# A change to a kernel

A Trainium2 kernel in Tile. Each change is traced through the code before it is run; then its result is given, and at the end why.

## The reference

~~~python
import jax, jax.numpy as jnp
from jax import lax
import numpy as np
D_MODEL = 2048
BATCH = 1
SEQ = 256
DEPTH = 2
N_MIXERS = 2
ROPE_THETA = 500000.0
NORM_EPS = 1e-6
BLOCK = 128
POS_OFFSET_MAX = 1024
NEG_INF = -1e30
MLA_HEADS = 16
MLA_Q_RANK = 512
MLA_KV_RANK = 512
MLA_NOPE = 128
MLA_ROPE = 64
MLA_V = 128
MLA_WIDTH = MLA_HEADS * MLA_V
MLA_IN = MLA_Q_RANK + MLA_KV_RANK + MLA_ROPE + MLA_WIDTH
SWA_Q_HEADS = 32
SWA_KV_HEADS = 4
SWA_GROUP = SWA_Q_HEADS // SWA_KV_HEADS
SWA_HEAD_DIM = 64
SWA_WINDOW = 128
SWA_ROPE_DIM = SWA_HEAD_DIM // 4
SWA_WIDTH = SWA_Q_HEADS * SWA_HEAD_DIM
SWA_KV_WIDTH = SWA_KV_HEADS * SWA_HEAD_DIM
SWA_IN = SWA_WIDTH + 2 * SWA_KV_WIDTH + SWA_WIDTH
N_MLA = (DEPTH + 1) // 2
N_SWA = DEPTH // 2
kernel_name = "interleaved_mla_swa_sink_gated_trunk"
def rmsnorm(x, g):
    xf = x.astype(jnp.float32)
    y = xf * lax.rsqrt(jnp.mean(xf * xf, axis=-1, keepdims=True) + NORM_EPS)
    return (y * g.astype(jnp.float32)).astype(x.dtype)
def rope(x, positions, rot_dim):
    half = rot_dim // 2
    inv_freq = ROPE_THETA ** (-jnp.arange(0, rot_dim, 2, dtype=jnp.float32) / rot_dim)
    ang = positions.astype(jnp.float32)[..., None] * inv_freq
    cos = jnp.cos(ang)[:, :, None, :]
    sin = jnp.sin(ang)[:, :, None, :]
    xf = x.astype(jnp.float32)
    x1, x2, rest = xf[..., :half], xf[..., half:rot_dim], xf[..., rot_dim:]
    out = jnp.concatenate([x1 * cos - x2 * sin, x2 * cos + x1 * sin, rest], axis=-1)
    return out.astype(x.dtype)
def mla_causal_attention(q_nope, q_rope, k_nope, k_rope, v):
    B, S, H, _ = q_nope.shape
    nb = S // BLOCK
    scale = (MLA_NOPE + MLA_ROPE) ** -0.5
    key_idx = jnp.arange(S)
    def one_block(i):
        start = i * BLOCK
        qn = lax.dynamic_slice_in_dim(q_nope, start, BLOCK, axis=1)
        qr = lax.dynamic_slice_in_dim(q_rope, start, BLOCK, axis=1)
        s = (jnp.einsum('bqhd,bkhd->bhqk', qn, k_nope)
             + jnp.einsum('bqhr,bkr->bhqk', qr, k_rope)).astype(jnp.float32) * scale
        q_idx = start + jnp.arange(BLOCK)
        causal = key_idx[None, :] <= q_idx[:, None]
        s = jnp.where(causal, s, NEG_INF)
        p = jax.nn.softmax(s, axis=-1).astype(v.dtype)
        return jnp.einsum('bhqk,bkhd->bqhd', p, v)
    out = lax.map(one_block, jnp.arange(nb))
    return out.transpose(1, 0, 2, 3, 4).reshape(B, S, H * MLA_V)
def mla_mixer(h, positions, w_in, q_norm, w_uq, kv_norm, w_ukv):
    B, S, _ = h.shape
    proj = h @ w_in
    c_q, c_kv, k_rope, gate = jnp.split(
        proj, [MLA_Q_RANK, MLA_Q_RANK + MLA_KV_RANK, MLA_Q_RANK + MLA_KV_RANK + MLA_ROPE], axis=-1)
    q = (rmsnorm(c_q, q_norm) @ w_uq).reshape(B, S, MLA_HEADS, MLA_NOPE + MLA_ROPE)
    q_nope = q[..., :MLA_NOPE]
    q_rope = rope(q[..., MLA_NOPE:], positions, MLA_ROPE)
    kv = (rmsnorm(c_kv, kv_norm) @ w_ukv).reshape(B, S, MLA_HEADS, MLA_NOPE + MLA_V)
    k_nope, v = kv[..., :MLA_NOPE], kv[..., MLA_NOPE:]
    k_rope = rope(k_rope[:, :, None, :], positions, MLA_ROPE)[:, :, 0, :]
    y = mla_causal_attention(q_nope, q_rope, k_nope, k_rope, v)
    return y, gate
def swa_sink_attention(q, k, v, sinks):
    B, S, _, D = q.shape
    nb = S // BLOCK
    qb = q.reshape(B, nb, BLOCK, SWA_KV_HEADS, SWA_GROUP, D)
    def band(t):
        tb = t.reshape(B, nb, BLOCK, SWA_KV_HEADS, D)
        prev = jnp.concatenate([jnp.zeros_like(tb[:, :1]), tb[:, :-1]], axis=1)
        return jnp.concatenate([prev, tb], axis=2)
    kw, vw = band(k), band(v)
    s = jnp.einsum('bnqhgd,bnkhd->bnhgqk', qb, kw).astype(jnp.float32) * (D ** -0.5)
    blk = jnp.arange(nb)[:, None, None]
    qi = jnp.arange(BLOCK)[None, :, None]
    kk = jnp.arange(2 * BLOCK)[None, None, :]
    diff = qi + BLOCK - kk
    key_abs = blk * BLOCK - BLOCK + kk
    valid = (diff >= 0) & (diff < SWA_WINDOW) & (key_abs >= 0)
    s = jnp.where(valid[None, :, None, None], s, NEG_INF)
    sink = sinks.astype(jnp.float32).reshape(1, 1, SWA_KV_HEADS, SWA_GROUP, 1, 1)
    m = jnp.maximum(jnp.max(s, axis=-1, keepdims=True), sink)
    e = jnp.exp(s - m)
    p = e / (jnp.sum(e, axis=-1, keepdims=True) + jnp.exp(sink - m))
    o = jnp.einsum('bnhgqk,bnkhd->bnqhgd', p.astype(v.dtype), vw)
    return o.reshape(B, S, SWA_WIDTH)
def swa_mixer(h, positions, w_in, sinks):
    B, S, _ = h.shape
    proj = h @ w_in
    q, k, v, gate = jnp.split(
        proj, [SWA_WIDTH, SWA_WIDTH + SWA_KV_WIDTH, SWA_WIDTH + 2 * SWA_KV_WIDTH], axis=-1)
    q = rope(q.reshape(B, S, SWA_Q_HEADS, SWA_HEAD_DIM), positions, SWA_ROPE_DIM)
    k = rope(k.reshape(B, S, SWA_KV_HEADS, SWA_HEAD_DIM), positions, SWA_ROPE_DIM)
    v = v.reshape(B, S, SWA_KV_HEADS, SWA_HEAD_DIM)
    y = swa_sink_attention(q, k, v, sinks)
    return y, gate
def setup_inputs(seed: int = 0) -> dict:
    key = jax.random.key(seed)
    ks = jax.random.split(key, 16)
    f32 = jnp.float32
    def nrm(k, shape, fan_in):
        return jax.random.normal(k, shape, f32) * fan_in ** -0.5
    def gain(k, shape):
        return 1.0 + 0.05 * jax.random.normal(k, shape, f32)
    x = jax.random.normal(ks[0], (BATCH, SEQ, D_MODEL), f32)
    offset = jax.random.randint(ks[1], (BATCH, 1), 0, POS_OFFSET_MAX, dtype=jnp.int32)
    positions = offset + jnp.arange(SEQ, dtype=jnp.int32)[None, :]
    return {
        "x": x,
        "positions": positions,
        "layer_norm": gain(ks[2], (DEPTH, D_MODEL)),
        "mla_w_in": nrm(ks[3], (N_MLA, D_MODEL, MLA_IN), D_MODEL),
        "mla_q_norm": gain(ks[4], (N_MLA, MLA_Q_RANK)),
        "mla_w_uq": nrm(ks[5], (N_MLA, MLA_Q_RANK, MLA_HEADS * (MLA_NOPE + MLA_ROPE)), MLA_Q_RANK),
        "mla_kv_norm": gain(ks[6], (N_MLA, MLA_KV_RANK)),
        "mla_w_ukv": nrm(ks[7], (N_MLA, MLA_KV_RANK, MLA_HEADS * (MLA_NOPE + MLA_V)), MLA_KV_RANK),
        "mla_w_out": nrm(ks[8], (N_MLA, MLA_WIDTH, D_MODEL), MLA_WIDTH),
        "swa_w_in": nrm(ks[9], (N_SWA, D_MODEL, SWA_IN), D_MODEL),
        "swa_sinks": jax.random.normal(ks[10], (N_SWA, SWA_Q_HEADS), f32),
        "swa_w_out": nrm(ks[11], (N_SWA, SWA_WIDTH, D_MODEL), SWA_WIDTH),
        "final_norm": gain(ks[12], (D_MODEL,)),
    }
def reference(x, positions, layer_norm, mla_w_in, mla_q_norm, mla_w_uq, mla_kv_norm,
              mla_w_ukv, mla_w_out, swa_w_in, swa_sinks, swa_w_out, final_norm):
    for i in range(DEPTH):
        h = rmsnorm(x, layer_norm[i])
        j = i // N_MIXERS
        if i % N_MIXERS == 0:
            y, gate = mla_mixer(h, positions, mla_w_in[j], mla_q_norm[j], mla_w_uq[j],
                                mla_kv_norm[j], mla_w_ukv[j])
            w_out = mla_w_out[j]
        else:
            y, gate = swa_mixer(h, positions, swa_w_in[j], swa_sinks[j])
            w_out = swa_w_out[j]
        x = x + (y * jax.nn.silu(gate)) @ w_out
    return rmsnorm(x, final_norm)
_drawn_inputs = setup_inputs
def setup_inputs(seed=0):
    import zlib
    import numpy as np
    out = dict(_drawn_inputs(seed))
    spreads = {}
    factors = {'layer_norm': 3.381, 'mla_q_norm': 8.0, 'mla_kv_norm': 6.509, 'swa_sinks': 13.211}
    for name, (base, spread) in spreads.items():
        noise = np.random.default_rng([zlib.crc32(name.encode()), seed]).standard_normal(out[name].shape)
        drawn = base * np.exp(spread * noise) if base else spread * noise
        out[name] = __import__('jax').numpy.asarray(drawn.astype(out[name].dtype))
    for name, factor in factors.items():
        out[name] = (out[name] * factor).astype(out[name].dtype)
    return out
~~~

## The kernel

This version passes the check below. Parts that the changes do not touch are left out, as marked.

~~~python
import math
from collections import deque
from contextlib import ExitStack
from functools import partial
import concourse.bass as bass
import concourse.tile as tile
from concourse import mybir
from concourse._compat import with_exitstack
from concourse.masks import make_identity
F32 = mybir.dt.float32
F32R = mybir.dt.float32r
I32 = mybir.dt.int32
AF = mybir.ActivationFunctionType
ALU = mybir.AluOpType
PSUM = bass.MemoryType.PSUM
P = 128
D = 2048
S = 256
KC = D // P
EPS = 1e-6
THETA = 500000.0
NEG = -1e30
BIG = 3.0e38
HEADS = 16
NOPE, ROPE, VD = 128, 64, 128
RANK = 512
RC = RANK // P
MLA_SCALE = (NOPE + ROPE) ** -0.5
QH, KVH, HD = 32, 4, 64
SWA_SCALE = HD ** -0.5
SWA_ROT = HD // 4
SUB = 1024
XQ = 4
WARM = 2
MASK_MLA = [(i + 16) % 32 for i in range(32)]
MASK_SWA = [i + 8 if i < 8 else i - 8 if i < 16 else i for i in range(32)]
class Weights:
    def __init__(self, nc, pool, raw_bufs, sub_bufs, ahead_load, ahead_split):
        self.nc, self.pool = nc, pool
        self.raw_bufs, self.sub_bufs = raw_bufs, sub_bufs
        self.ahead_load, self.ahead_split = ahead_load, ahead_split
        self.pieces, self.raw = [], {}
        self.loaded = self.done = self.used = 0
        self.ready = deque()
    def add(self, ap, width, step=SUB, beside=0):
        for at in range(0, width, step):
            n = min(step, width - at)
            self.pieces.append((ap[:, at:at + n], n, beside))
    def load(self, upto):
        while self.loaded < min(upto, len(self.pieces)):
            ap, width, _ = self.pieces[self.loaded]
            t = self.pool.tile([P, width], F32, tag="wraw", name="wraw", bufs=self.raw_bufs)
            self.nc.sync.dma_start(out=t, in_=ap)
            self.raw[self.loaded] = t
            self.loaded += 1
    def split(self, upto):
        while self.done < min(upto, len(self.pieces)):
            self.load(self.done + 1 + self.ahead_load)
            src, (_, n, beside) = self.raw.pop(self.done), self.pieces[self.done]
            self.done += 1
            hi = self.pool.tile([P, n], F32R, tag="whi", name="whi", bufs=self.sub_bufs)
            lo = self.pool.tile([P, n], F32R, tag="wlo", name="wlo", bufs=self.sub_bufs)
            if beside:
                for i, t in enumerate((hi, lo)):
                    t = t.rearrange("p (k a c) -> p k a c", a=2, c=beside)
                    part = src[:, i * n // 2:(i + 1) * n // 2].rearrange("p (k c) -> p k c", c=beside)
                    self.nc.scalar.copy(out=t[:, :, 0, :], in_=part)
                    self.nc.vector.tensor_tensor(out=t[:, :, 1, :], in0=part, in1=t[:, :, 0, :].bitcast(F32),
                                                 op=ALU.subtract)
            else:
                self.nc.scalar.copy(out=hi, in_=src)
                self.nc.vector.tensor_tensor(out=lo, in0=src, in1=hi.bitcast(F32), op=ALU.subtract)
            self.ready.append((hi, lo))
    def next(self):
        self.split(self.used + 1 + self.ahead_split)
        self.used += 1
        return self.ready.popleft()
@with_exitstack
def trunk(ctx: ExitStack, tc: tile.TileContext, a: dict):
    nc = tc.nc
    mm, act, dve, pool = nc.tensor.matmul, nc.scalar, nc.vector, nc.gpsimd
    const = ctx.enter_context(tc.tile_pool(name="const", bufs=1))
    wpool = ctx.enter_context(tc.tile_pool(name="wpool", bufs=1))
    work = ctx.enter_context(tc.tile_pool(name="work", bufs=2))
    ps_p = ctx.enter_context(tc.tile_pool(name="ps_p", bufs=3, space=PSUM))
    ps_s = ctx.enter_context(tc.tile_pool(name="ps_s", bufs=2, space=PSUM))
    ps_t = ctx.enter_context(tc.tile_pool(name="ps_t", bufs=1, space=PSUM))
    ps_y = ctx.enter_context(tc.tile_pool(name="ps_y", bufs=1, space=PSUM))
    w = Weights(nc, wpool, raw_bufs=5, sub_bufs=4, ahead_load=3, ahead_split=2)
    w.add(a["w_c"][0], SUB, SUB // 2)
    for k in range(1, KC):
        w.add(a["w_c"][k], SUB)
    w.add(a["w_kr"], SUB, beside=ROPE)
    for g in range(HEADS // 2):
        uq, ukv = a["w_uq"][g], a["w_ukv"][g]
        keys, turns = (ukv[:, 0:1024], 1024), (uq[:, 1024:], 512)
        for ap, n in [(uq[:, 0:1024], 1024)] + ([turns, keys] if g == 0 else [keys, turns]) + [(ukv[:, 1024:], 1024)]:
            w.add(ap, n)
        for j in range(2):
            w.add(a["w_g0"][2 * g + j], D)
    for c in range(KC):
        w.add(a["w_o0"][c], D)
    for c in range(2):
        w.add(a["w_k1"][c], D)
    for c in range(2):
        w.add(a["w_v1"][c], D)
    for c in range(2):
        w.add(a["w_q1"][c], D)
    for c in range(KC):
        if c + 2 < KC:
            w.add(a["w_q1"][c + 2], D)
        w.add(a["w_g1"][c], D)
    for c in range(KC):
        w.add(a["w_o1"][c], D)
    first = const.tile([P, 1], F32, name="first")
    dve.memset(first, 0.0)
    act.activation(out=first, in_=first, func=AF.Sin)
    w.load(1)
    gains = const.tile([P, 3 * KC + 2 * RC], F32, name="gains")
    nc.sync.dma_start(out=gains, in_=a["gains"])
    g0, g1, gf = gains[:, 0:KC], gains[:, KC:2 * KC], gains[:, 2 * KC:3 * KC]
    gq, gkv = gains[:, 3 * KC:3 * KC + RC], gains[:, 3 * KC + RC:]
    x_t = [const.tile([P, XQ, S], F32, name=f"x{i}") for i in range(KC // XQ)]
    def xc(c):
        return x_t[c // XQ][:, c % XQ, :]
    for j in range(XQ):
        nc.sync.dma_start(out=xc(j), in_=a["x"][0][:, j, :])
        w.load(j + 2)
    freqs = const.tile([P, 4], F32, name="freqs")
    pos_i = work.tile([P, S], I32, tag="ro3", name="pos_i")
    sinks = const.tile([P, QH], F32, name="sinks")
    ident = const.tile([P, P], F32, name="ident")
    make_identity(nc, ident)
    fold = const.tile([P, P], F32, name="fold")
    pool.memset(fold, 0.0)
# ... lines 136 to 138 left out
    ones = const.tile([P, 2], F32, name="ones")
    pool.memset(ones, 1.0)
    mhalf = const.tile([P, 2], F32, name="mhalf")
    pool.memset(mhalf, -0.5)
    mask_c = const.tile([P, 2 * P], F32, name="mask_c")
    mask_w = const.tile([P, 2 * P], F32, name="mask_w")
# ... lines 145 to 151 left out
    hs = [const.tile([P, 2, S], F32R, name=f"hs{c}") for c in range(KC)]
    ys = [const.tile([P, 2, S], F32R, name=f"ys{c}") for c in range(KC)]
    def tiny(name, n=2, bufs=2):
        return work.tile([P, n], F32, tag=name, name=name, bufs=bufs)
    def split(dst, src):
        act.copy(out=dst[:, 0, :], in_=src)
        dve.tensor_tensor(out=dst[:, 1, :], in0=src, in1=dst[:, 0, :].bitcast(F32), op=ALU.subtract)
    def split_scaled(dst, src, col):
        act.activation(out=dst[:, 0, :], in_=src, func=AF.Copy, scale=col)
        dve.scalar_tensor_tensor(out=dst[:, 1, :], in0=src, scalar=col, in1=dst[:, 0, :].bitcast(F32),
                                 op0=ALU.mult, op1=ALU.subtract)
    class Squares:
        def __init__(self, name):
            self.acc = const.tile([P, S], F32, tag=name.rstrip("12"), name=name)
            self.n = 0
        def add(self, src):
            if self.n == 0:
                act.activation(out=self.acc, in_=src, func=AF.Square)
            else:
                t = work.tile([P, S], F32, tag="sq", name="sq", bufs=1)
                act.activation(out=t, in_=src, func=AF.Square)
                pool.tensor_tensor(out=self.acc, in0=self.acc, in1=t, op=ALU.add)
            self.n += 1
        def total(self, t):
            for i in range(2):
                mm(t[:, 2 * i:2 * i + 2], lhsT=self.acc[:, i * P:(i + 1) * P], rhs=ones, start=True, stop=True)
            return t.rearrange("p (i j) -> p i j", j=2)[:, :, 0]
    def rsqrt(name, tot, n, times=None):
        e = tiny("rs_e")
        if times is None:
            dve.tensor_scalar(out=e, in0=tot, scalar1=1.0 / n, scalar2=EPS, op0=ALU.mult, op1=ALU.add)
        else:
            dve.tensor_tensor(out=e, in0=tot, in1=times, op=ALU.mult)
            dve.tensor_tensor(out=e, in0=e, in1=times, op=ALU.mult)
            dve.tensor_scalar(out=e, in0=e, scalar1=1.0 / n, scalar2=EPS, op0=ALU.mult, op1=ALU.add)
        r = const.tile([P, 2], F32, name=name)
        pool.tensor_tensor(out=r, in0=e, in1=mhalf, op=ALU.pow)
        return r
    def row(name, col, t):
        for i in range(2):
            mm(t[:, i * P:(i + 1) * P], lhsT=col[:, i:i + 1].to_broadcast([P, P]), rhs=ident,
               start=True, stop=True)
        r = const.tile([P, S], F32, tag="sB" if name == "skB" else "rB", name=name)
        act.copy(out=r, in_=t)
        return r
    def proj(ps, lhs, rhs, first, last):
        wh, wl = lhs
        mm(ps, lhsT=wh, rhs=rhs[:, 0, :], start=first, stop=False)
        mm(ps, lhsT=wh, rhs=rhs[:, 1, :], start=False, stop=False)
        mm(ps, lhsT=wl, rhs=rhs[:, 0, :], start=False, stop=last)
    def slab(ps, half, src):
        hi, lo = w.next()
        k0 = half * (KC // 2)
        for k in range(k0, k0 + KC // 2):
            n = slice((k - k0) * P, (k - k0 + 1) * P)
            proj(ps[:, 0:S], (hi[:, n], lo[:, n]), src[k], k == 0, k == KC - 1)
    def bank(pool_, tag):
        return pool_.tile([P, 512], F32, tag=tag, name=tag)
# ... lines 210 to 212 left out
    MAGIC = 12582912.0
    def rope_tables(name, i, pos_f):
        ang = work.tile([P, S], F32, tag="ro1", name="rt_a")
        k = work.tile([P, S], F32, tag="ro2", name="rt_k")
# ... lines 217 to 222 left out
        sn = const.tile([P, S], F32, tag=f"sin_{name}", name=f"sin_{name}")
        cs = const.tile([P, S], F32, tag=f"cos_{name}", name=f"cos_{name}")
# ... lines 225 to 230 left out
    def rope(out, ps, cs, sn, mask):
        t1 = work.tile([P, S], F32, tag="ro1", name="ro1")
        t2 = work.tile([P, S], F32, tag="ro2", name="ro2")
        dve.tensor_tensor(out=t1, in0=ps, in1=cs, op=ALU.mult)
        dve.stream_shuffle(out=t2, in_=ps, mask=mask)
        dve.tensor_tensor(out=t2, in0=t2, in1=sn, op=ALU.mult)
        dve.tensor_tensor(out=out, in0=t1, in1=t2, op=ALU.add)
    def stack_pair(dst, src):
        for j, r in ((0, slice(0, 64)), (1, slice(64, 128))):
            o = slice(64, 128) if j == 0 else slice(0, 64)
            act.copy(out=dst[r, j, :], in_=src[r, :])
            dve.tensor_tensor(out=dst[o, j, :], in0=src[r, :], in1=dst[r, j, :].bitcast(F32), op=ALU.subtract)
    def stack_same(dhi, dlo, src, r):
        o = slice(64, 128) if r.start == 0 else slice(0, 64)
        act.copy(out=dhi[r, :], in_=src[r, :])
        act.copy(out=dhi[o, :], in_=src[r, :])
        dve.tensor_tensor(out=dlo[r, :], in0=src[r, :], in1=dhi[r, :].bitcast(F32), op=ALU.subtract)
        dve.tensor_tensor(out=dlo[o, :], in0=src[r, :], in1=dhi[r, :].bitcast(F32), op=ALU.subtract)
    def softmax(ps, j, nm, sm, mask, scale, sink):
        p = work.tile([P, 3 * P], F32, tag="p", name="p", bufs=3)
        for i in range(2):
            cols = slice(0, P) if i == 0 else slice(P, 3 * P)
            src = ps[:, 0:P] if i == 0 else ps[:, S:2 * S]
            m = mask
            if i == 0:
# ... lines 256 to 258 left out
            dve.tensor_tensor_reduce(out=p[:, cols], in0=src, in1=m,
                                     scale=scale if isinstance(scale, float) else scale[:, i:i + 1],
                                     scalar=BIG if sink is None else sink, op0=ALU.add, op1=ALU.min,
                                     accum_out=nm[:, c:c + 1])
            act.activation(out=p[:, cols], in_=p[:, cols], func=AF.Exp, scale=-1.0, bias=nm[:, c:c + 1],
                           accum_out=sm[:, c:c + 1])
        return p
    def normalise(p, ri, j):
        act.activation(out=p[:, 0:P], in_=p[:, 0:P], func=AF.Copy, scale=ri[:, j:j + 1])
        act.activation(out=p[:, P:], in_=p[:, P:], func=AF.Copy, scale=ri[:, 2 + j:3 + j])
    def turn(pair, both):
        t = ps_t.tile([P, 2, 512], F32, tag="pt", name="pt")
        for j, p in enumerate(pair):
            for i in range(2):
                nc.tensor.transpose(t[:, 0, j * S + i * P:j * S + (i + 1) * P], p[:, i * P:(i + 1) * P], ident)
            nc.tensor.transpose(t[:, 1, j * P:(j + 1) * P], p[:, 2 * P:3 * P], ident)
        t = t.rearrange("p b c -> p (b c)")
        n = (6 if both else 4) * P
        hi = work.tile([P, 6 * P], F32R, tag="pth", name="pth", bufs=1)
        lo = work.tile([P, 6 * P], F32R, tag="ptl", name="ptl", bufs=1)
        act.copy(out=hi[:, 0:n], in_=t[:, 0:n])
        dve.tensor_tensor(out=lo[:, 0:n], in0=t[:, 0:n], in1=hi[:, 0:n].bitcast(F32), op=ALU.subtract)
        if both:
            return hi, lo
        one = work.tile([P, 2 * P], F32, tag="pt1", name="pt1", bufs=1)
        act.copy(out=one, in_=t[:, n:6 * P])
        return hi, lo, one
    def silu(ps, rB):
        hx = work.tile([P, S], F32, tag="hx", name="hx", bufs=2)
        th = work.tile([P, S], F32, tag="th", name="th", bufs=1)
        out = work.tile([P, S], F32, tag="sg", name="sg", bufs=2)
        dve.scalar_tensor_tensor(out=hx, in0=ps, scalar=0.5, in1=rB, op0=ALU.mult, op1=ALU.mult)
        act.activation(out=th, in_=hx, func=AF.Tanh)
        dve.scalar_tensor_tensor(out=out, in0=th, scalar=1.0, in1=hx, op0=ALU.add, op1=ALU.mult)
        return out
    lat = {n: [const.tile([P, 2, S], F32R, tag=f"lat{n}{c}", name=f"c{n}{c}") for c in range(RC)] for n in "qk"}
    sq_x = Squares("sq_x")
    sq_c = {n: Squares(f"sq_{n}") for n in "qk"}
    banks = [bank(ps_p, "pp"), bank(ps_p, "pp"), bank(ps_s, "sc"), bank(ps_s, "sc")]
    acc = [banks[c // 2][:, c % 2 * S:(c % 2 + 1) * S] for c in range(2 * RC)]
    tables = {}
    def finish(c):
        n, i = ("q", c) if c < RC else ("k", c - RC)
        split_scaled(lat[n][i], acc[c], (gq if n == "q" else gkv)[:, i:i + 1])
        sq_c[n].add(acc[c])
    zero = ys[0]
    dve.memset(zero.bitcast(F32), 0.0)
    for n in range(WARM):
        for b in banks:
            mm(b, lhsT=zero[:, 0, 0:P], rhs=zero.rearrange("p a q -> p (a q)"), start=True, stop=n < WARM - 1)
    for k in range(KC):
        if k in (1, 3, 6):
            i = (1, 3, 6).index(k) + 1
            nc.sync.dma_start(out=x_t[i], in_=a["x"][i])
        if k == 3:
            nc.sync.dma_start(out=freqs, in_=a["freqs"])
            nc.sync.dma_start(out=pos_i, in_=a["pos"].partition_broadcast(P))
            nc.sync.dma_start(out=sinks, in_=a["sinks"].partition_broadcast(P))
        split_scaled(hs[k], xc(k), g0[:, k:k + 1])
        if k == 0:
            for half in range(2):
                hi, lo = w.next()
                for ws, x in ((hi, 0), (hi, 1), (lo, 0)):
                    for c in range(RC):
                        mm(acc[half * RC + c], lhsT=ws[:, c * P:(c + 1) * P], rhs=hs[0][:, x, :],
# ... lines 324 to 341 left out
        if k == 6:
            pos_f = const.tile([P, S], F32, name="pos_f")
# ... lines 344 to 353 left out
    krn = work.tile([P, S], F32, tag="yg", name="krn", bufs=2)
    act.copy(out=krn, in_=ps)
    krs = const.tile([P, 2, S], F32R, name="krs")
    def up(ps, hi, lo, src, at=0):
        for k in range(RC):
            n = slice(at + k * P, at + (k + 1) * P)
            proj(ps, (hi[:, n], lo[:, n]), src[k], k == 0, k == RC - 1)
    def mix(g, vt, pt, sgs):
        (vh, vl, v1), (pth, ptl, pt1) = vt, pt
        yp = bank(ps_y, "yp")
        vj, nj = [slice(j * VD, (j + 1) * VD) for j in range(2)], [slice(j * S, (j + 1) * S) for j in range(2)]
        for j in range(2):
            mm(yp[:, nj[j]], lhsT=vh[:, vj[j]], rhs=pth[:, nj[j]], start=j == 0, stop=False)
        for j in range(2):
            mm(yp[:, j * S + P:(j + 1) * S], lhsT=v1[:, vj[j]], rhs=pt1[:, j * P:(j + 1) * P], start=False, stop=False)
        for j in range(2):
            mm(yp[:, nj[j]], lhsT=vl[:, vj[j]], rhs=pth[:, nj[j]], start=False, stop=False)
            mm(yp[:, nj[j]], lhsT=vh[:, vj[j]], rhs=ptl[:, nj[j]], start=False, stop=j == 1)
        for j in range(2):
            n = slice(j * S, (j + 1) * S)
            yg = work.tile([P, S], F32, tag="yg", name="yg", bufs=2)
            dve.tensor_tensor(out=yg, in0=yp[:, n], in1=sgs[j], op=ALU.mult)
            split(ys[2 * g + j], yg)
    def ranks():
        t = bank(ps_y, "yp")
        tot = [q.total(t[:, 4 * i:4 * i + 4]) for i, q in enumerate((sq_x, sq_c["q"], sq_c["k"]))]
        r0 = rsqrt("r0", tot[0], D)
        sqc = rsqrt("sqc", tot[1], RANK, r0)
        nsq = const.tile([P, 2], F32, name="nsq")
# ... lines 383 to 385 left out
        sk = const.tile([P, 2], F32, name="sk")
# ... lines 387 to 391 left out
        mm(ps, lhsT=fold, rhs=krn, start=True, stop=True)
        kr = work.tile([P, S], F32, tag="ro3", name="ro3")
# ... lines 394 to 398 left out
        sc = bank(ps_s, "sc")
        o, t = sc[:, 0:S].rearrange("p (a q) -> p a q", a=2), slice(0, P)
        mm(o, lhsT=qs[:, j, t], rhs=krs[:, :, t], start=True, stop=False)
        mm(o, lhsT=qh[:, j, t], rhs=kk[:, j, :, t], start=False, stop=False)
        mm(o, lhsT=ql[:, j, t], rhs=kk[:, j, :, t], start=False, stop=True)
        o, t = sc[:, S:2 * S], slice(P, S)
        mm(o, lhsT=qs[:, j, t], rhs=krs[:, 0, :], start=True, stop=False)
        mm(o, lhsT=qs[:, j, t], rhs=krs[:, 1, :], start=False, stop=False)
        mm(o, lhsT=qh[:, j, t], rhs=kk[:, j, 0, :], start=False, stop=False)
        mm(o, lhsT=qh[:, j, t], rhs=kk[:, j, 1, :], start=False, stop=False)
        mm(o, lhsT=ql[:, j, t], rhs=kk[:, j, 0, :], start=False, stop=True)
        return softmax(sc, j, nm, sm, mask_c, nsq, None)
    def rope_parts(qs):
        ps = bank(ps_p, "pp")[:, 0:S]
        up(ps, *w.next(), lat["q"])
        qr = work.tile([P, S], F32, tag="ro3", name="ro3")
        rope(qr, ps, cos0, sin0, MASK_MLA)
        stack_pair(qs, qr)
    held = None
    for g in range(HEADS // 2):
        ps = bank(ps_p, "pp")
        hi, lo = w.next()
        for j in range(2):
            up(ps[:, j * S:(j + 1) * S], hi, lo, lat["q"], j * RC * P)
        qh = work.tile([P, 2, S], F32R, tag="qh", name="qh", bufs=1)
        ql = work.tile([P, 2, S], F32R, tag="ql", name="ql", bufs=1)
# ... lines 425 to 427 left out
        qs = work.tile([P, 2, S], F32R, tag="qs", name="qs")
# ... lines 429 to 432 left out
        hi, lo = w.next()
        for j in range(2):
            up(ps[:, j * S:(j + 1) * S], hi, lo, lat["k"], j * RC * P)
        kf = work.tile([P, 2, S], F32, tag="f2", name="kf", bufs=1)
        kk = work.tile([P, 2, 2, S], F32R, tag="kk", name="kk", bufs=1)
# ... lines 438 to 440 left out
        dve.tensor_tensor(out=kk[:, :, 1, :], in0=kf, in1=kk[:, :, 0, :].bitcast(F32), op=ALU.subtract)
        if held:
            pt = turn(held[1], False)
            rope_parts(qs)
        ps = bank(ps_p, "pp")
        hi, lo = w.next()
        for i in range(2):
            t = slice(i * P, (i + 1) * P)
            for k in range(RC):
                n = slice(k * S, (k + 1) * S)
                o = ps[:, i * S:(i + 1) * S]
                mm(o, lhsT=lat["k"][k][:, 0, t], rhs=hi[:, n], start=k == 0, stop=False)
                mm(o, lhsT=lat["k"][k][:, 0, t], rhs=lo[:, n], start=False, stop=False)
                mm(o, lhsT=lat["k"][k][:, 1, t], rhs=hi[:, n], start=False, stop=k == RC - 1)
        if held:
            mix(g - 1, held[0], pt, held[2])
        vh = work.tile([P, S], F32R, tag="vh", name="vh", bufs=1)
        vl = work.tile([P, S], F32R, tag="vl", name="vl", bufs=1)
        v1 = work.tile([P, S], F32, tag="v1", name="v1", bufs=1)
        act.activation(out=vh, in_=ps[:, 0:S], func=AF.Copy, scale=sk[:, 0:1])
        dve.scalar_tensor_tensor(out=vl, in0=ps[:, 0:S], scalar=sk[:, 0:1], in1=vh.bitcast(F32),
                                 op0=ALU.mult, op1=ALU.subtract)
        act.activation(out=v1, in_=ps[:, S:], func=AF.Copy, scale=sk[:, 1:2])
        pair, sgs = [], []
        for step in range(4):
            if step % 2 == 0:
                ps = bank(ps_p, "pp")
            if step == 3 and g == HEADS // 2 - 1:
                pt = turn(pair, False)
            slab(ps, step % 2, hs)
            if step % 2 == 1:
                sgs.append(silu(ps[:, 0:S], r0B))
            if step == 0:
                nm, sm, ri = tiny("nm", 4), tiny("sm", 4), tiny("ri", 4)
                for j in range(2):
                    pair.append(pair_scores(j, nm, sm, qh, ql, qs, kk))
                dve.reciprocal(out=ri, in_=sm)
                for j in range(2):
                    normalise(pair[j], ri, j)
        held = (vh, vl, v1), pair, sgs
    mix(HEADS // 2 - 1, held[0], pt, held[2])
    sq_x1 = Squares("sq_x1")
    for c in range(KC):
        ps = bank(ps_p, "pp")
        for half in range(2):
            slab(ps, half, ys)
        dve.tensor_tensor(out=xc(c), in0=ps[:, 0:S], in1=xc(c), op=ALU.add)
        split_scaled(hs[c], xc(c), g1[:, c:c + 1])
        sq_x1.add(xc(c))
    kps = []
    for c in range(2):
        ps = bank(ps_p, "pp")
        slab(ps, 0, hs)
        slab(ps, 1, hs)
        kps.append(ps)
    r1 = rsqrt("r1", sq_x1.total(bank(ps_y, "yp")[:, 0:4]), D)
    vs = [const.tile([P, KVH, 2, HD], F32R, tag=f"latq{i}", name=f"vs{i}") for i in range(2)]
    vps = [bank(ps_s, "sc")[:, 0:S] for _ in range(2)]
    for q in range(4):
        if q == 1:
            r1B = row("r1B", r1, bank(ps_y, "yp")[:, 0:S])
            cos1R = const.tile([P, S], F32, tag="cos_mla", name="cos1R")
            sin1R = const.tile([P, S], F32, tag="sin_mla", name="sin1R")
            dve.tensor_tensor(out=cos1R, in0=cos1, in1=r1B, op=ALU.mult)
            dve.tensor_tensor(out=sin1R, in0=sin1, in1=r1B, op=ALU.mult)
            k1s = [const.tile([P, 2, S], F32R, tag=f"latk{j}", name=f"k1s{j}") for j in range(KVH)]
            for c in range(2):
                kf1 = work.tile([P, S], F32, tag="ro3", name="ro3")
                rope(kf1, kps[c][:, 0:S], cos1R, sin1R, MASK_SWA)
                for j in range(2):
                    stack_same(k1s[2 * c + j][:, 0, :], k1s[2 * c + j][:, 1, :], kf1, slice(64 * j, 64 * (j + 1)))
        hi, lo = w.next()
        for i in range(2):
            t = slice(i * P, (i + 1) * P)
            for k in range(4):
                kk = 4 * q + k
                n = slice(k * S, (k + 1) * S)
                mm(vps[i], lhsT=hs[kk][:, 0, t], rhs=hi[:, n], start=kk == 0, stop=False)
                mm(vps[i], lhsT=hs[kk][:, 0, t], rhs=lo[:, n], start=False, stop=False)
                mm(vps[i], lhsT=hs[kk][:, 1, t], rhs=hi[:, n], start=False, stop=kk == KC - 1)
    for i in range(2):
        v = vps[i].rearrange("p (h d) -> p h d", d=HD)
        act.activation(out=vs[i][:, :, 0, :], in_=v, func=AF.Copy, scale=r1[:, i:i + 1])
        dve.scalar_tensor_tensor(out=vs[i][:, :, 1, :], in0=v, scalar=r1[:, i:i + 1],
                                 in1=vs[i][:, :, 0, :].bitcast(F32), op0=ALU.mult, op1=ALU.subtract)
    nsink = const.tile([P, QH], F32, name="nsink")
    dve.tensor_scalar(out=nsink, in0=sinks, scalar1=-1.0, scalar2=None, op0=ALU.mult)
    qs_of, sg_of, p_of, pt_of, y_of = {}, {}, {}, {}, {}
    def query(c):
        ps = bank(ps_p, "pp")
        slab(ps, 0, hs)
        yield
        slab(ps, 1, hs)
        qf = work.tile([P, S], F32, tag="ro3", name="ro3")
        rope(qf, ps[:, 0:S], cos1R, sin1R, MASK_SWA)
        qs_of[c] = work.tile([P, 2, S], F32R, tag="qs", name="qs", bufs=2)
        stack_pair(qs_of[c], qf)
        yield
    def gate(c):
        ps = bank(ps_p, "pp")
        slab(ps, 0, hs)
        yield
        slab(ps, 1, hs)
        sg_of[c] = silu(ps[:, 0:S], r1B)
        yield
    def scores(c):
        kv = 2 * c // (QH // KVH)
        nm, sm, ri = tiny("nm", 4), tiny("sm", 4), tiny("ri", 4)
        pair = []
        for j in range(2):
            sc = bank(ps_s, "sc")
            o, t = sc[:, 0:S].rearrange("p (a q) -> p a q", a=2), slice(0, P)
            mm(o, lhsT=qs_of[c][:, j, t], rhs=k1s[kv][:, :, t], start=True, stop=True)
            o, t = sc[:, S:2 * S], slice(P, S)
            mm(o, lhsT=qs_of[c][:, j, t], rhs=k1s[kv][:, 0, :], start=True, stop=False)
            mm(o, lhsT=qs_of[c][:, j, t], rhs=k1s[kv][:, 1, :], start=False, stop=True)
            h = 2 * c + j
            pair.append(softmax(sc, j, nm, sm, mask_w, -SWA_SCALE, nsink[:, h:h + 1]))
        e = tiny("es", 4)
        dve.tensor_tensor(out=e.rearrange("p (i j) -> p i j", j=2), in0=nm.rearrange("p (i j) -> p i j", j=2),
                          in1=sinks[:, 2 * c:2 * c + 2].rearrange("p (i j) -> p i j", i=1).to_broadcast([P, 2, 2]),
                          op=ALU.add)
        act.activation(out=e, in_=e, func=AF.Exp)
        dve.tensor_tensor(out=e, in0=e, in1=sm, op=ALU.add)
        dve.reciprocal(out=ri, in_=e)
        for j in range(2):
            normalise(pair[j], ri, j)
        p_of[c] = pair
    def values(c):
        kv = 2 * c // (QH // KVH)
        v0, v1 = (v[:, kv, :, :].rearrange("p a d -> p (a d)") for v in vs)
        pt = pt_of.pop(c)
        yp = bank(ps_y, "yp")
        late = yp.rearrange("p (j i q) -> p j i q", j=2, i=2)[:, :, 1, :]
        for n, p in enumerate(pt):
            for j in range(2):
                o = slice(j * S, (j + 1) * S)
                mm(yp[:, o], lhsT=v0, rhs=p[:, o], start=n == 0 and j == 0, stop=False)
        for n, p in enumerate(pt):
            mm(late, lhsT=v1, rhs=p[:, 4 * P:].rearrange("p (j q) -> p j q", j=2), start=False, stop=n == 1)
        t = work.tile([P, S], F32, tag="vh", name="fo", bufs=1)
        for j in range(2):
            act.copy(out=t[j * HD:(j + 1) * HD, :], in_=yp[(1 - j) * HD:(2 - j) * HD, j * S:(j + 1) * S])
        y = work.tile([P, S], F32, tag=("vl", "v1")[c % 2], name="y", bufs=1)
        for j in range(2):
            n = slice(j * HD, (j + 1) * HD)
            dve.tensor_tensor(out=y[n, :], in0=yp[n, j * S:(j + 1) * S], in1=t[n, :], op=ALU.add)
        y_of[c] = y
    def gated(c):
        yg = work.tile([P, S], F32, tag="yg", name="yg", bufs=2)
        dve.tensor_tensor(out=yg, in0=y_of.pop(c), in1=sg_of.pop(c), op=ALU.mult)
        split(ys[c], yg)
    for c in range(2):
        for _ in query(c):
            pass
        if c == 0:
            scores(0)
    ends = [gate(c) for c in range(KC)]
    for c in range(KC):
        if c + 2 < KC:
            q = query(c + 2)
            next(q)
        elif c + 1 < KC:
            next(ends[c])
        if c > 0:
            values(c - 1)
            gated(c - 1)
        pt_of[c] = turn(p_of.pop(c), True)
        if c + 1 < KC:
            scores(c + 1)
        if c + 2 < KC:
            next(q)
            next(ends[c])
            next(ends[c])
        elif c + 1 < KC:
            next(ends[c])
            next(ends[c + 1])
            next(ends[c + 1])
    sq_x2 = Squares("sq_x2")
    for c in range(KC - 2):
        ps = bank(ps_p, "pp")
        for half in range(2):
            slab(ps, half, ys)
            if c == 0 and half == 0:
                values(KC - 1)
                gated(KC - 1)
        dve.tensor_tensor(out=xc(c), in0=ps[:, 0:S], in1=xc(c), op=ALU.add)
        sq_x2.add(xc(c))
        dve.tensor_scalar(out=xc(c), in0=xc(c), scalar1=gf[:, c:c + 1], scalar2=None, op0=ALU.mult)
    tail = range(KC - 2, KC)
    last = {}
    for c in tail:
        last[c] = [w.next(), w.next()]
        ps = bank(ps_p, "pp")[:, 0:S]
        for k in range(KC):
            n = slice(k % (KC // 2) * P, (k % (KC // 2) + 1) * P)
            mm(ps, lhsT=last[c][k // (KC // 2)][1][:, n], rhs=ys[k][:, 0, :], start=k == 0, stop=k == KC - 1)
        dve.tensor_tensor(out=xc(c), in0=ps, in1=xc(c), op=ALU.add)
    def chunk(c, t):
        ps = bank(ps_p, "pp")[:, 0:S].rearrange("p (a q) -> p a q", a=2)
        for k in range(KC):
            n = slice(k % (KC // 2) * P, (k % (KC // 2) + 1) * P)
            mm(ps, lhsT=last[c][k // (KC // 2)][0][:, n], rhs=ys[k][:, :, t], start=k == 0, stop=k == KC - 1)
        xl = xc(c)[:, t]
        for n in range(2):
            dve.tensor_tensor(out=xl, in0=ps[:, n, :], in1=xl, op=ALU.add)
        sq = work.tile([P, P], F32, tag=("hx", "yg")[c % 2], name="sql", bufs=2)
        act.activation(out=sq, in_=xl, func=AF.Square)
        return sq
    def norm(t, parts):
        tot = bank(ps_y, "yp")[:, 0:2]
        parts = [sq_x2.acc[:, t]] + parts
        for n, p in enumerate(parts):
            mm(tot, lhsT=p, rhs=ones, start=n == 0, stop=n == len(parts) - 1)
        e, r2 = tiny("rs_e"), tiny("r2")
        act.activation(out=e, in_=tot, func=AF.Copy, scale=1.0 / D, bias=EPS)
        pool.tensor_tensor(out=r2, in0=e, in1=mhalf, op=ALU.pow)
        for c in tail:
            dve.tensor_scalar(out=xc(c)[:, t], in0=xc(c)[:, t], scalar1=gf[:, c:c + 1], scalar2=None, op0=ALU.mult)
        return r2
    def scaled(i, t, r2):
        r2B = bank(ps_s, "sc")[:, 0:P]
        mm(r2B, lhsT=r2[:, 0:1].to_broadcast([P, P]), rhs=ident, start=True, stop=True)
        r2B = r2B.rearrange("p (a q) -> p a q", a=1)
        for n in range(KC // XQ):
            for h in range(0, XQ, 2):
                o = x_t[n][:, h:h + 2, t]
                dve.tensor_tensor(out=o, in0=o, in1=r2B.to_broadcast([P, 2, P]), op=ALU.mult)
                if n == 0:
                    nc.sync.dma_start(out=a["out"][i, n][:, h:h + 2, :], in_=o)
            if n > 0:
                nc.sync.dma_start(out=a["out"][i, n], in_=x_t[n][:, :, t])
    t0, t1 = slice(0, P), slice(P, S)
    parts = [chunk(c, t0) for c in tail]
    sq = chunk(KC - 2, t1)
    r2 = norm(t0, parts)
    parts = [sq, chunk(KC - 1, t1)]
    scaled(0, t0, r2)
    scaled(1, t1, norm(t1, parts))
def _chunks(m):
    k, n = m.shape
    return m.reshape(k // P, P, n // P, P).transpose(2, 1, 0, 3).reshape(n // P, P, k)
def kernel(x, positions, layer_norm, mla_w_in, mla_q_norm, mla_w_uq, mla_kv_norm, mla_w_ukv,
           mla_w_out, swa_w_in, swa_sinks, swa_w_out, final_norm):
    import numpy as np
    import concourse.bacc as bacc
    from concourse.bass_utils import run_bass_kernel_spmd
    x, layer_norm, mla_w_in, mla_q_norm, mla_w_uq, mla_kv_norm, mla_w_ukv, mla_w_out, swa_w_in, \
        swa_sinks, swa_w_out, final_norm = (np.asarray(v) for v in (
            x, layer_norm, mla_w_in, mla_q_norm, mla_w_uq, mla_kv_norm, mla_w_ukv, mla_w_out,
            swa_w_in, swa_sinks, swa_w_out, final_norm))
    G = HEADS // 2
    perm = np.r_[0:16, 32:48, 16:32, 48:64]
    def cols(v):
        return v.reshape(-1, P).T
    def rank(m, n):
        return m.reshape(RC, P, G, n).transpose(2, 1, 0, 3)
    w_in = mla_w_in[0]
    uq = mla_w_uq[0].reshape(RANK, G, 2, NOPE + ROPE)
    ukv = mla_w_ukv[0].reshape(RANK, G, 2, NOPE + VD)
    nope = [rank(uq[:, :, j, :NOPE], NOPE).reshape(G, P, -1) for j in range(2)]
    rope_ = rank(uq[:, :, :, NOPE:][..., perm].reshape(RANK, G, 2 * ROPE), 2 * ROPE).reshape(G, P, -1)
    keys = [rank(ukv[:, :, j, :NOPE], NOPE).reshape(G, P, -1) for j in range(2)]
    vals = rank(ukv[:, :, :, NOPE:].reshape(RANK, G, 2 * VD), 2 * VD).reshape(G, P, -1)
    s_in = swa_w_in[0]
    kv_w = KVH * HD
# ... lines 707 to 709 left out
    for p in range(P):
# ... lines 711 to 713 left out
        if r < SWA_ROT:
            freqs[p, 2] = f1[r % 8]
            freqs[p, 3] = -1.0 if r < 8 else 1.0
    arrays = {
        "x": x[0].reshape(S, KC // XQ, XQ, P).transpose(1, 3, 2, 0),
        "pos": np.asarray(positions).reshape(1, S),
        "gains": np.concatenate([cols(layer_norm[0]), cols(layer_norm[1]), cols(final_norm),
                                 cols(mla_q_norm[0]), cols(mla_kv_norm[0])], axis=1),
        "sinks": swa_sinks[0].reshape(1, QH),
        "freqs": freqs,
        "w_c": w_in[:, :2 * RANK].reshape(KC, P, 2 * RANK),
        "w_kr": w_in[:, 2 * RANK:2 * RANK + ROPE][:, perm].reshape(KC, P, ROPE).transpose(1, 0, 2).reshape(P, -1),
        "w_g0": _chunks(w_in[:, 2 * RANK + ROPE:]),
        "w_uq": np.concatenate(nope + [rope_], axis=2),
        "w_ukv": np.concatenate(keys + [vals], axis=2),
        "w_o0": _chunks(mla_w_out[0]),
        "w_q1": _chunks(s_in[:, :D]),
        "w_k1": _chunks(s_in[:, D:D + kv_w]),
        "w_v1": s_in[:, D + kv_w:D + 2 * kv_w].reshape(2, KC // 2, P, kv_w).transpose(0, 2, 1, 3).reshape(2, P, -1),
        "w_g1": _chunks(s_in[:, D + 2 * kv_w:]),
        "w_o1": _chunks(swa_w_out[0]),
    }
    nc = bacc.Bacc("TRN2", target_bir_lowering=False, num_devices=1)
    ins, aps = {}, {}
    for name, v in arrays.items():
        v = np.ascontiguousarray(v)
        ins[f"in_{name}"] = v
        aps[name] = nc.dram_tensor(f"in_{name}", v.shape, mybir.dt.from_np(v.dtype), kind="ExternalInput").ap()
    aps["out"] = nc.dram_tensor("out_0", (2, KC // XQ, P, XQ, P), F32, kind="ExternalOutput").ap()
    with tile.TileContext(nc) as tc:
        trunk(tc, aps)
    r = run_bass_kernel_spmd(nc, [ins], core_ids=[0])
    got = r.results[0]["out_0"]
    return np.ascontiguousarray(got.transpose(0, 4, 1, 3, 2).reshape(1, S, D))
~~~

## The check

Each version is built for the chip and then run in the instruction-level simulator with its race detector on. The run must end, and the outputs must be finite and agree with the reference within bounds. A version can fail by a data race, a semaphore race, a deadlock, NaN or inf, wrong values, a read of memory that it has not written, or a refusal by the build. The simulator fills memory that was never written with NaN and refuses most reads of bytes that still belong to an earlier tile. Tile gives a tile its slot at its first write; tiles of one tag take their slots in the order in which the code first writes them, while other ready work may be reordered; a deadlock over slots is found when the kernel is built.

## Change 1, to the kernel above

~~~diff
--- before.py
+++ after.py
@@ -32,6 +32,7 @@
 SUB = 1024
 XQ = 4
 WARM = 2
+OFF = 16
 MASK_MLA = [(i + 16) % 32 for i in range(32)]
 MASK_SWA = [i + 8 if i < 8 else i - 8 if i < 16 else i for i in range(32)]
 class Weights:
@@ -106,10 +107,14 @@
         w.add(a["w_v1"][c], D)
     for c in range(2):
         w.add(a["w_q1"][c], D)
-    for c in range(KC):
+    w.add(a["w_g1"][0], D)
+    for c in range(KC - 1):
         if c + 2 < KC:
             w.add(a["w_q1"][c + 2], D)
-        w.add(a["w_g1"][c], D)
+        for g, half in ((c, 1), (c + 1, 0)):
+            if g > 0:
+                w.add(a["w_g1"][g][:, half * SUB:(half + 1) * SUB], SUB)
+    w.add(a["w_g1"][KC - 1][:, SUB:], SUB)
     for c in range(KC):
         w.add(a["w_o1"][c], D)
     first = const.tile([P, 1], F32, name="first")
@@ -274,8 +279,8 @@
             nc.tensor.transpose(t[:, 1, j * P:(j + 1) * P], p[:, 2 * P:3 * P], ident)
         t = t.rearrange("p b c -> p (b c)")
         n = (6 if both else 4) * P
-        hi = work.tile([P, 6 * P], F32R, tag="pth", name="pth", bufs=1)
-        lo = work.tile([P, 6 * P], F32R, tag="ptl", name="ptl", bufs=1)
+        at = 3 * OFF if both else 0
+        hi, lo = (work.tile([P, 6 * P + 4 * OFF], F32R, tag=n, name=n, bufs=1)[:, at:at + 6 * P] for n in ("pth", "ptl"))
         act.copy(out=hi[:, 0:n], in_=t[:, 0:n])
         dve.tensor_tensor(out=lo[:, 0:n], in0=t[:, 0:n], in1=hi[:, 0:n].bitcast(F32), op=ALU.subtract)
         if both:
@@ -291,7 +296,9 @@
         act.activation(out=th, in_=hx, func=AF.Tanh)
         dve.scalar_tensor_tensor(out=out, in0=th, scalar=1.0, in1=hx, op0=ALU.add, op1=ALU.mult)
         return out
-    lat = {n: [const.tile([P, 2, S], F32R, tag=f"lat{n}{c}", name=f"c{n}{c}") for c in range(RC)] for n in "qk"}
+    latq = const.tile([P, RC, 2, S], F32R, tag="latq", name="cq")
+    lat = {"q": [latq[:, c] for c in range(RC)],
+           "k": [const.tile([P, 2, S], F32R, tag=f"latk{c}", name=f"ck{c}") for c in range(RC)]}
     sq_x = Squares("sq_x")
     sq_c = {n: Squares(f"sq_{n}") for n in "qk"}
     banks = [bank(ps_p, "pp"), bank(ps_p, "pp"), bank(ps_s, "sc"), bank(ps_s, "sc")]
@@ -465,8 +472,6 @@
         for step in range(4):
             if step % 2 == 0:
                 ps = bank(ps_p, "pp")
-            if step == 3 and g == HEADS // 2 - 1:
-                pt = turn(pair, False)
             slab(ps, step % 2, hs)
             if step % 2 == 1:
                 sgs.append(silu(ps[:, 0:S], r0B))
@@ -478,12 +483,14 @@
                 for j in range(2):
                     normalise(pair[j], ri, j)
         held = (vh, vl, v1), pair, sgs
-    mix(HEADS // 2 - 1, held[0], pt, held[2])
+    pt = turn(held[1], False)
     sq_x1 = Squares("sq_x1")
     for c in range(KC):
         ps = bank(ps_p, "pp")
         for half in range(2):
             slab(ps, half, ys)
+            if c == 0 and half == 0:
+                mix(HEADS // 2 - 1, held[0], pt, held[2])
         dve.tensor_tensor(out=xc(c), in0=ps[:, 0:S], in1=xc(c), op=ALU.add)
         split_scaled(hs[c], xc(c), g1[:, c:c + 1])
         sq_x1.add(xc(c))
@@ -494,7 +501,8 @@
         slab(ps, 1, hs)
         kps.append(ps)
     r1 = rsqrt("r1", sq_x1.total(bank(ps_y, "yp")[:, 0:4]), D)
-    vs = [const.tile([P, KVH, 2, HD], F32R, tag=f"latq{i}", name=f"vs{i}") for i in range(2)]
+    vsb = const.tile([P, RC * 2 * S], F32R, tag="latq", name="vs")
+    vs = [vsb[:, OFF + 2 * S * i:OFF + 2 * S * (i + 1)].rearrange("p (h a d) -> p h a d", h=KVH, a=2) for i in range(2)]
     vps = [bank(ps_s, "sc")[:, 0:S] for _ in range(2)]
     for q in range(4):
         if q == 1:
@@ -590,18 +598,17 @@
         yg = work.tile([P, S], F32, tag="yg", name="yg", bufs=2)
         dve.tensor_tensor(out=yg, in0=y_of.pop(c), in1=sg_of.pop(c), op=ALU.mult)
         split(ys[c], yg)
+    ends = [gate(c) for c in range(KC)]
     for c in range(2):
         for _ in query(c):
             pass
-        if c == 0:
-            scores(0)
-    ends = [gate(c) for c in range(KC)]
+    scores(0)
+    for _ in range(2):
+        next(ends[0])
     for c in range(KC):
         if c + 2 < KC:
             q = query(c + 2)
             next(q)
-        elif c + 1 < KC:
-            next(ends[c])
         if c > 0:
             values(c - 1)
             gated(c - 1)
@@ -610,11 +617,11 @@
             scores(c + 1)
         if c + 2 < KC:
             next(q)
+        if 0 < c < KC - 1:
             next(ends[c])
-            next(ends[c])
-        elif c + 1 < KC:
-            next(ends[c])
+        if c + 1 < KC:
             next(ends[c + 1])
+        if c + 2 == KC:
             next(ends[c + 1])
     sq_x2 = Squares("sq_x2")
     for c in range(KC - 2):
@@ -636,9 +643,12 @@
             n = slice(k % (KC // 2) * P, (k % (KC // 2) + 1) * P)
             mm(ps, lhsT=last[c][k // (KC // 2)][1][:, n], rhs=ys[k][:, 0, :], start=k == 0, stop=k == KC - 1)
         dve.tensor_tensor(out=xc(c), in0=ps, in1=xc(c), op=ALU.add)
-    def chunk(c, t):
+    outs = iter([const.tile([P, XQ * P], F32, tag=f"hs{c}", name=f"o{c}") for c in range(2 * KC // XQ)])
+    def chunk(c, t, between=None):
         ps = bank(ps_p, "pp")[:, 0:S].rearrange("p (a q) -> p a q", a=2)
         for k in range(KC):
+            if between and k in between:
+                between[k]()
             n = slice(k % (KC // 2) * P, (k % (KC // 2) + 1) * P)
             mm(ps, lhsT=last[c][k // (KC // 2)][0][:, n], rhs=ys[k][:, :, t], start=k == 0, stop=k == KC - 1)
         xl = xc(c)[:, t]
@@ -647,36 +657,71 @@
         sq = work.tile([P, P], F32, tag=("hx", "yg")[c % 2], name="sql", bufs=2)
         act.activation(out=sq, in_=xl, func=AF.Square)
         return sq
-    def norm(t, parts):
-        tot = bank(ps_y, "yp")[:, 0:2]
-        parts = [sq_x2.acc[:, t]] + parts
-        for n, p in enumerate(parts):
-            mm(tot, lhsT=p, rhs=ones, start=n == 0, stop=n == len(parts) - 1)
+    def weighted(c, t):
+        dve.tensor_scalar(out=xc(c)[:, t], in0=xc(c)[:, t], scalar1=gf[:, c:c + 1], scalar2=None, op0=ALU.mult)
+    def total(tot, sq, first, stop):
+        mm(tot, lhsT=sq, rhs=ones, start=first, stop=stop)
+    def scale(tot):
         e, r2 = tiny("rs_e"), tiny("r2")
         act.activation(out=e, in_=tot, func=AF.Copy, scale=1.0 / D, bias=EPS)
         pool.tensor_tensor(out=r2, in0=e, in1=mhalf, op=ALU.pow)
-        for c in tail:
-            dve.tensor_scalar(out=xc(c)[:, t], in0=xc(c)[:, t], scalar1=gf[:, c:c + 1], scalar2=None, op0=ALU.mult)
         return r2
-    def scaled(i, t, r2):
+    def first_half(r2):
         r2B = bank(ps_s, "sc")[:, 0:P]
         mm(r2B, lhsT=r2[:, 0:1].to_broadcast([P, P]), rhs=ident, start=True, stop=True)
+        return r2B
+    def first_out(r2B):
         r2B = r2B.rearrange("p (a q) -> p a q", a=1)
         for n in range(KC // XQ):
+            o = next(outs)
+            ov = o.rearrange("p (a q) -> p a q", a=XQ)
             for h in range(0, XQ, 2):
-                o = x_t[n][:, h:h + 2, t]
-                dve.tensor_tensor(out=o, in0=o, in1=r2B.to_broadcast([P, 2, P]), op=ALU.mult)
+                dve.tensor_tensor(out=ov[:, h:h + 2, :], in0=x_t[n][:, h:h + 2, t0], in1=r2B.to_broadcast([P, 2, P]),
+                                  op=ALU.mult)
+            nc.sync.dma_start(out=a["out"][0].rearrange("(n p x) -> n p x", n=KC // XQ, p=P)[n], in_=o)
+    turned = {}
+    def turn_out(cs):
+        for c in cs:
+            n = c // XQ
+            if n not in turned:
                 if n == 0:
-                    nc.sync.dma_start(out=a["out"][i, n][:, h:h + 2, :], in_=o)
-            if n > 0:
-                nc.sync.dma_start(out=a["out"][i, n], in_=x_t[n][:, :, t])
+                    t = ps_t.tile([P, 2, 512], F32, tag="pt", name="pt")
+                    turned[0], turned[1] = t[:, 0, :], t[:, 1, :]
+                else:
+                    turned[n] = bank(ps_p, "pp")
+            nc.tensor.transpose(turned[n][:, c % XQ * P:(c % XQ + 1) * P], xc(c)[:, t1], ident)
     t0, t1 = slice(0, P), slice(P, S)
-    parts = [chunk(c, t0) for c in tail]
-    sq = chunk(KC - 2, t1)
-    r2 = norm(t0, parts)
-    parts = [sq, chunk(KC - 1, t1)]
-    scaled(0, t0, r2)
-    scaled(1, t1, norm(t1, parts))
+    tots = [bank(ps_y, "yp")[:, 0:2], bank(ps_s, "sc")[:, 0:2]]
+    sq0 = [chunk(c, t0) for c in tail]
+    for c in tail:
+        weighted(c, t0)
+    sq1 = []
+    def half0():
+        total(tots[0], sq_x2.acc[:, t0], True, False)
+        for n in range(2):
+            total(tots[0], sq0[n], False, n == 1)
+        sq0.append(scale(tots[0]))
+    def half1():
+        sq0.append(first_half(sq0.pop()))
+    sq1.append(chunk(KC - 2, t1, {KC - 3: half0}))
+    weighted(KC - 2, t1)
+    sq1.append(chunk(KC - 1, t1, {KC - 2: half1}))
+    total(tots[1], sq_x2.acc[:, t1], True, False)
+    total(tots[1], sq1[0], False, False)
+    weighted(KC - 1, t1)
+    turn_out(range(KC - XQ))
+    total(tots[1], sq1[1], False, True)
+    r2 = scale(tots[1])
+    first_out(sq0[-1])
+    turn_out(range(KC - XQ, KC))
+    for n in (0, 2, 1, 3):
+        o = next(outs)
+        if n < 2:
+            act.activation(out=o, in_=turned[n], func=AF.Copy, scale=r2[:, 0:1])
+        else:
+            dve.tensor_scalar(out=o, in0=turned[n], scalar1=r2[:, 0:1], scalar2=None, op0=ALU.mult)
+        (act if n < 2 else nc.sync).dma_start(
+            out=a["out"][1].rearrange("(t d) -> t d", t=P)[:, n * XQ * P:(n + 1) * XQ * P], in_=o)
 def _chunks(m):
     k, n = m.shape
     return m.reshape(k // P, P, n // P, P).transpose(2, 1, 0, 3).reshape(n // P, P, k)
@@ -739,9 +784,10 @@
         v = np.ascontiguousarray(v)
         ins[f"in_{name}"] = v
         aps[name] = nc.dram_tensor(f"in_{name}", v.shape, mybir.dt.from_np(v.dtype), kind="ExternalInput").ap()
-    aps["out"] = nc.dram_tensor("out_0", (2, KC // XQ, P, XQ, P), F32, kind="ExternalOutput").ap()
+    aps["out"] = nc.dram_tensor("out_0", (2, P * D), F32, kind="ExternalOutput").ap()
     with tile.TileContext(nc) as tc:
         trunk(tc, aps)
     r = run_bass_kernel_spmd(nc, [ins], core_ids=[0])
     got = r.results[0]["out_0"]
-    return np.ascontiguousarray(got.transpose(0, 4, 1, 3, 2).reshape(1, S, D))
+    upper = got[0].reshape(KC // XQ, P, XQ, P).transpose(3, 0, 2, 1).reshape(P, D)
+    return np.ascontiguousarray(np.concatenate([upper, got[1].reshape(P, D)])[None])
~~~

### Trace

1. The diff, hunk by hunk.
   - A new constant `OFF = 16`.
   - `w_g1` pieces are queued in halves, interleaved with `w_q1`.
   - `turn`: tags `pth`/`ptl` grow to 832 columns, viewed at offset 48 or 0.
   - `lat["q"]` becomes slices of one `latq` tile; `vs` becomes slices of one tile in the same tag.
   - The last MLA `turn` and `mix` move later.
   - SWA schedule: `gate(c+1)` begins at the end of trip `c`.
   - Tail: new `outs` tiles in tags `hs0`..`hs7`; `between` callbacks; totals in a `yp` and an `sc` bank; the second token half is transposed through a `pt` tile and two `pp` banks.
   - DRAM output `(2, P * D)` and host reassembly.

2. Weights: does the queue order equal the use order? Queued: q0, q1, g0 (both halves). Trip 0 adds q2 and g1h0, since `if g > 0` drops (0,1). Trip 1 adds q3, g1h1, g2h0. Trip 13 adds q15, g13h1, g14h0. Trip 14 adds g14h1, g15h0, and after the loop comes g15h1.
   Used: query(0), query(1), two `next(ends[0])`. At c=0, q2 both halves, then `next(ends[1])` takes g1h0; `0 < c` is false. At c=1, q3, g1h1, g2h0. At c=13, q15, g13h1, g14h0. At c=14 no query, then g14h1, g15h0, and through `c + 2 == KC` g15h1. At c=15 nothing. The two lists agree, and each half is 1024 columns, as `slab` expects.

3. Is `sg_of[c-1]` present when `gated(c-1)` pops it? Gate 0 ends before the loop; gate c ends in trip c through `0 < c < KC - 1`; gate 15 ends in trip 14. The `sg` tag has two slots: in trip 14 sg14 and sg15 are live, and `gated(13)` was issued earlier in that trip. `qs`: query(2) needs the slot of qs0, whose reader `scores(0)` precedes it; query(3) at c=1 needs qs1, read by `scores(1)` in trip 0. Nothing waits on a later write.

4. PSUM across the suspended gate. Gate c+1 holds one `pp` bank through trip c+1; query(c+3) takes a second; gate c+2 takes the third only after gate c+1's second `slab`. Query(c+4) then finds a free bank, gate c+1's having been freed by `silu`. Can matmuls issued while the gate is open disturb its sum? The Trainium skill's PSUM page says that `first_mm` clears bits only in its own bank and quadrants; values, turn and scores use `yp`, `pt` and `sc`. The open sum survives.

5. The moved MLA end. `pt = turn(held[1], False)` runs after group 7, with `held` set by that trip. Does a slab read ys[14] or ys[15] before `mix(7)` writes them? `slab(ps, 0, ys)` reads ys[0..7]; mix follows; `slab(ps, 1, ys)` reads 8..15. `vh`, `vl`, `v1`, `pth`, `ptl`, `pt1` and the two `sg` tiles have no new writer in between. That question closes on `if c == 0 and half == 0`.

6. `turn` views. `for n in ("pth", "ptl")` is a generator expression, so its `n` is private and the integer `n` stays. With both, at=48 and the view is 48..816 of 832; otherwise 0..768. `p[:, 4 * P:]` is taken from the 768-wide view, so `rearrange` still sees 256 columns. The start is 192 bytes, a multiple of 4. Only view bytes are read, and `act.copy(out=hi[:, 0:n]...)` with the subtract writes all 768 before `values` reads them. With False only 512 columns are written, and `mix` reads `nj`, up to 512.

7. Space grows by 2·64·4 = 512 bytes; is the total near the limit? Visible `const`, in bytes: small tiles, ident, fold, masks, gains and x_t 19936; hs and ys 65536; squares 3072; five small vectors 160; rB, sB 2048; four tables 4096; pos_f 1024; lat 16384; krs 2048; nsink 128: 114432. `wpool`: 5·4096 + 8·4096 = 53248. `work`: 44032 with the grown tags, plus 384 for tiny tiles. Sum 212096 against about 212,800, so about 700 remain (about 1,200 before). Hidden lines may allocate something more; a hidden kilobyte would exceed this. They mostly appear to reuse named tags, but that stays open. The `hs0`..`hs7` tiles are 2048 bytes each, the size of an `hs` tile, and add nothing if an untagged tile's name is its tag, which the bufs=1 pool with sixteen live `hs` tiles is consistent with.

8. `latq` and `vs`. The old tile is 4·2·256 = 2048 elements and the new one `RC * 2 * S` = 2048. `latq[:, c]` is [P,2,S], as `proj` and `split_scaled` index it. `vs[i]` covers 16..528 and 528..1040, each 512 = 4·2·64, and both are written over all heads and both planes. The last reader of latq is group 7's query projections, in the earlier layer, so the tag frees.

9. Tail tiles. `outs` are allocated up front but take slots at first write; the last `hs` readers are gate 15's slabs, long before. `sq0` uses one `hx` and one `yg` slot, `sq1` the other two. `half0` at k=13 of chunk(14,t1) reads `sq0[0]`, `sq0[1]`, both made; it appends r2. `half1` replaces that by the broadcast bank, so `sq0[-1]` is r2B. `tots[1]` is created early but first written after r2B's bank; two `sc` slots hold both. `t0` and `t1` are assigned before any call.

10. PE order and cycles. half1's matmul waits for r2 (GpSimd), which waits for ACT's `e`, which waits for totals already issued ahead on PE. No wait points at a later PE instruction. The totals in `tots[1]` pause for transposes into other banks, so their bits remain set; `stop` comes with `sq1[1]`. GpSimd's operands `e` and `mhalf` are in SBUF, as the engine needs.

11. Values of the second half. `weighted(14,t1)` and `weighted(15,t1)` precede the transposes of chunks 12..15; chunks 0..13 were multiplied by `gf` in the loop. Is the squared input still unweighted? `act.activation(... AF.Square)` is issued in `chunk`, before `weighted`, and Tile orders that overwrite. A transpose gives [token, channel]; columns `c % XQ * P` of bank n are channel c·128+p, matching the x layout. r2[:, 0:1] is then per token, which is per partition. ps_t's two banks hold n=0,1; n=2,3 take `pp` banks, each filled by four 128-column fp32 transposes.

12. Outputs. First half: DRAM index [n,p,a,q]; the host `transpose(3, 0, 2, 1)` gives [q,n,a,p], the right channel order. Second half: [t,d] in 512-column stripes for n = 0..3. Each `outs` tile is written once whole before its DMA, eight in total. DVE's `first_out` has one PSUM input. ACT and DVE read different banks, and a DMA from ACT is a legal issuing queue.

13. Weighing. No order, slot, bank or index fault appears. The remaining risk is step 7's narrow space, which hidden lines could close. The riskiest new access is the gate's bank held open across a trip, closed by the three `pp` slots and the matching queue order of step 2. The forecast is a pass.

Verdict before the run: it passes the check (chance of passing: 85 in 100).

### Result

The version passed the check.

## Why change 1 passed

A near version gave wrong values:

~~~text
output 0 (1, 256, 2048): relative error 5.736e-01 (under 2e-2 is asked for); farthest at (0, 29, 32): 1.396621823310852 for -1.4344497919082642
~~~

From that version to this one:

~~~diff
--- before.py
+++ after.py
@@ -108,8 +108,12 @@
     for c in range(2):
         w.add(a["w_q1"][c], D)
-    for c in range(KC):
+    w.add(a["w_g1"][0], D)
+    for c in range(KC - 1):
         if c + 2 < KC:
             w.add(a["w_q1"][c + 2], D)
-        w.add(a["w_g1"][c], D)
+        for g, half in ((c, 1), (c + 1, 0)):
+            if g > 0:
+                w.add(a["w_g1"][g][:, half * SUB:(half + 1) * SUB], SUB)
+    w.add(a["w_g1"][KC - 1][:, SUB:], SUB)
     for c in range(KC):
         w.add(a["w_o1"][c], D)
~~~

The place most easily broken is the pairing of weight pieces with their users. `next()` returns `self.ready.popleft()`, so a piece carries no name and goes to whichever `slab` calls next. This rule is in the code.

Change 1 moves gate 0 before the loop and spreads each of gates 1 to 14 over two trips; gate 15 runs whole in trip 14. The use order becomes q0, q1, g0, then q2 and the first half of g1, then q3, the second half of g1 and the first half of g2. The new `w.add` lines, with `for g, half in ((c, 1), (c + 1, 0))` and `if g > 0`, queue exactly that.

The near version differs only in those lines: it kept `w.add(a["w_g1"][c], D)` behind each `w_q1[c + 2]`. Gate 0 then takes both halves of q2, query 2 takes g0, and the first half of gate 1 takes the first half of q3. Every piece in this stretch is `[P, 1024]`, so nothing is refused and the numbers stay finite. The second halves of gates 1 to 13 still get their own pieces, and from the second half of gate 13 on the two streams agree throughout, so `w_o1` is aligned. The wrong queries and gates fit the reported relative error of 5.736e-01. In the passing kernel before the change, the loop used query `c + 2` and then gate `c` whole, matching the old queue.

On a chip. No chip run of this version is shown, and a pass in the simulator leaves that open.

The trace in hindsight. The forecast was right. Step 2 decided it: it set the queue beside the calls for trips 0, 1, 13 and 14 and found them equal, which is what the near version lacked. The space sum of step 7 recounts to 212096 bytes with small tiles rounded up to 32 bytes; it rested on left-out lines and on a guess that an untagged tile's name is its tag. The pass settles that the build found room for every tile and that the `hs0` to `hs7` reuse gives right values; it does not show the exact bytes spare.

To carry over. When a change reorders consumers of a first-in-first-out weight queue whose pieces share one shape, write out the queue order and the call order for the first, middle and last trips and compare them piece by piece.
